# A change to a kernel

A Trainium2 kernel in Tile. Each change is traced through the code before it is run; then its result is given, and at the end why.

## The inputs

From the reference program:

~~~python
D_MODEL = 1024
BATCH = 1
SEQ = 256
DEPTH = 2
CHUNK = 64
N_META = 16
CONV_WIDTH = 31
POOL_WINDOWS = (2, 4, 8, 16)
N_POOL_GROUPS = len(POOL_WINDOWS)
POOL_GROUP = D_MODEL // N_POOL_GROUPS
D_FF = 2816
N_EXPERTS = 8
TOP_K = 2
D_FF_EXPERT = 3584
N_MIX_A = (DEPTH + 1) // 2
N_MIX_B = DEPTH // 2
N_DENSE = (DEPTH + 1) // 2
N_MOE = DEPTH // 2
RMS_EPS = 1e-6
LN_EPS = 1e-5
kernel_name = "hybrid_conv_pool_moe_encoder"
_drawn_inputs = setup_inputs
def setup_inputs(seed: int = 0) -> dict:
    key = jax.random.key(seed)
    ks = iter(jax.random.split(key, 32))
    D = D_MODEL
    def nrm(shape, fan_in):
        return jax.random.normal(next(ks), shape, jnp.float32) * (fan_in ** -0.5)
    def gain(shape):
        return 1.0 + 0.05 * jax.random.normal(next(ks), shape, jnp.float32)
    def bias(shape):
        return 0.02 * jax.random.normal(next(ks), shape, jnp.float32)
    return {
        "x": jax.random.normal(next(ks), (BATCH, SEQ, D), jnp.float32),
        "meta_tokens": jax.random.normal(next(ks), (N_META, D), jnp.float32),
        "conv_w_pw1": nrm((N_MIX_A, D, 2 * D), D),
        "conv_b_pw1": bias((N_MIX_A, 2 * D)),
        "conv_w_dw": nrm((N_MIX_A, CONV_WIDTH, D), CONV_WIDTH),
        "conv_b_dw": bias((N_MIX_A, D)),
        "conv_ln_g": gain((N_MIX_A, D)),
        "conv_ln_b": bias((N_MIX_A, D)),
        "conv_w_pw2": nrm((N_MIX_A, D, D), D),
        "conv_b_pw2": bias((N_MIX_A, D)),
        "pool_w_group": nrm((N_MIX_B, N_POOL_GROUPS, POOL_GROUP, POOL_GROUP), POOL_GROUP),
        "pool_scale": gain((N_MIX_B, D)),
        "ffn_w_gate": nrm((N_DENSE, D, D_FF), D),
        "ffn_w_up": nrm((N_DENSE, D, D_FF), D),
        "ffn_w_down": nrm((N_DENSE, D_FF, D), D_FF),
        "moe_w_router": nrm((N_MOE, D, N_EXPERTS), D),
        "moe_w_gate": nrm((N_MOE, N_EXPERTS, D, D_FF_EXPERT), D),
        "moe_w_up": nrm((N_MOE, N_EXPERTS, D, D_FF_EXPERT), D),
        "moe_w_down": nrm((N_MOE, N_EXPERTS, D_FF_EXPERT, D), D_FF_EXPERT),
        "mix_norm_g": gain((DEPTH, D)),
        "ffn_norm_g": gain((DEPTH, D)),
        "final_norm_g": gain((D,)),
    }
def setup_inputs(seed=0):
    import zlib
    import numpy as np
    out = dict(_drawn_inputs(seed))
    spreads = {}
    factors = {'conv_ln_b': 3.159}
    for name, (base, spread) in spreads.items():
        noise = np.random.default_rng([zlib.crc32(name.encode()), seed]).standard_normal(out[name].shape)
        drawn = base * np.exp(spread * noise) if base else spread * noise
        out[name] = __import__('jax').numpy.asarray(drawn.astype(out[name].dtype))
    for name, factor in factors.items():
        out[name] = (out[name] * factor).astype(out[name].dtype)
    return out
~~~

## The kernel

This version passes the check below. Parts that the changes do not touch are left out, as marked.

~~~python
import numpy as np
import concourse.bass as bass
import concourse.tile as tile
from concourse import mybir
F32 = mybir.dt.float32
F32R = mybir.dt.float32r
I32 = mybir.dt.int32
U32 = mybir.dt.uint32
AF = mybir.ActivationFunctionType
OP = mybir.AluOpType
PSUM = bass.MemoryType.PSUM
D = 1024
SEQ = 256
META = 16
T = SEQ + META
KC = D // 128
TAPS = 31
DFF = 2816
FC = DFF // 128
FH = FC // 2
NE = 8
DFE = 3584
FT = DFE // 512
WINDOWS = (2, 4, 8, 16)
RMS_EPS = 1e-6
LN_EPS = 1e-5
RAW, RAW_BUFS = 2048, 9
UNIT, W_BUFS = 1024, 6
PE_TAPS = ((4, 7), (5, TAPS), (6, TAPS), (7, TAPS))
DG = 8
ABOUT = 5
POOL_AFTER = (2, 4, 6, 7)
COLS = {}
_o = 0
for _n, _w in (("b_pw1", 16), ("w_dw", KC * TAPS), ("b_dw", KC), ("ln_g", KC), ("ln_b", KC),
               ("b_pw2", KC), ("mix_g0", KC), ("mix_g1", KC), ("ffn_g0", KC), ("ffn_g1", KC),
               ("pool_scale", KC), ("w_router", KC * NE)):
    COLS[_n] = slice(_o, _o + _w)
    _o += _w
NSMALL = _o
class Weights:
    def __init__(self, nc, raw_pool, hi_pool, lo_pool, tiles):
        self.nc, self.raw_pool, self.hi_pool, self.lo_pool = nc, raw_pool, hi_pool, lo_pool
        self.tiles, self.units = tiles, []
        for i, (_, sizes) in enumerate(tiles):
            s = 0
            for n in sizes:
                self.units.append((i, s, n))
                s += n
        self.raw, self.done = {}, {}
        self.loaded = self.n_hi = self.n_lo = self.used = self.freed = 0
    def load(self, parts=False):
        if self.loaded == len(self.tiles):
            return
        src, sizes = self.tiles[self.loaded]
        t = self.raw_pool.tile([128, RAW], F32, name="raw")
        s = 0
        for n in sizes if parts else [sum(sizes)]:
            self.nc.sync.dma_start(t[:, s:s + n], src[:, s:s + n])
            s += n
        self.raw[self.loaded] = t
        self.loaded += 1
    def hi(self, upto=None):
        end = min(self.freed + W_BUFS, len(self.units))
        while self.n_hi < (end if upto is None else min(end, upto)):
            i, s, n = self.units[self.n_hi]
            hi = self.hi_pool.tile([128, UNIT], F32R, name="w_hi")
            lo = self.lo_pool.tile([128, UNIT], F32R, name="w_lo")
            self.nc.scalar.copy(hi[:, :n], self.raw[i][:, s:s + n])
            self.done[self.n_hi] = (hi[:, :n], lo[:, :n])
            self.n_hi += 1
    def lo(self):
        while self.n_lo < self.n_hi:
            i, s, n = self.units[self.n_lo]
            hi, lo = self.done[self.n_lo]
            self.nc.vector.tensor_sub(lo, self.raw[i][:, s:s + n], hi.bitcast(F32))
            self.n_lo += 1
            if self.n_lo == len(self.units) or self.units[self.n_lo][0] != i:
                del self.raw[i]
                self.load()
    def next(self):
        self.used += 1
        assert self.used <= self.n_lo
        return self.done.pop(self.used - 1)
    def release(self, n=1):
        self.freed += n
        self.hi()
def body(tc, xT, w_pw1, w_pw2, w_gu, w_dn, w_pool, m_gate, m_up, m_down, small, final_g, out):
    from contextlib import ExitStack
    nc = tc.nc
    PE, ACT, DVE, POOL = nc.tensor, nc.scalar, nc.vector, nc.gpsimd
    ctx = ExitStack()
    def pool(stack, name, bufs=1, **kw):
        return stack.enter_context(tc.tile_pool(name=name, bufs=bufs, reuse_waits="tile", **kw))
# ... lines 95 to 99 left out
    sm = consts.tile([128, NSMALL], F32)
    nc.scalar.dma_start(sm, small)
    def col(name, i):
        return sm[:, COLS[name]][:, i:i + 1]
    hs = ctx.enter_context(ExitStack())
    hp = pool(hs, "hp", side="right")
    dense = ctx.enter_context(ExitStack())
    act = pool(dense, "act", side="right")
    tmp = pool(dense, "tmp", 2, side="right")
    h = hp.tile([128, KC, T], F32, name="h")
    for k in range(0, KC, 2):
        nc.sync.dma_start(h[:, k:k + 2], xT[:, k:k + 2])
    tiles = []
    for j in range(KC):
        tiles.append((w_pw1[j], [1024, 1024]))
    for j in range(KC // 2):
        tiles.append((w_pw2[j], [1024, 1024]))
    for s in range(2):
        for f in range(FH):
            tiles.append((w_gu[s * FH + f], [1024, 1024]))
        for m in range(KC):
            tiles.append((w_dn[s, m], [768, 640]))
            if s == 1 and m in POOL_AFTER:
                tiles.append((w_pool[POOL_AFTER.index(m)], [512]))
    steps = [(e, f) for e in range(NE) for f in range(FT)]
    def moe_tile(w, i):
        e, f = steps[i]
        for p in range(2):
            tiles.append((w[e, f, p], [1024, 1024]))
    for i in range(len(steps)):
        moe_tile(m_gate, i)
        moe_tile(m_up, i)
        if i:
            moe_tile(m_down, i - 1)
    moe_tile(m_down, len(steps) - 1)
    W = Weights(nc, raw_pool, hi_pool, lo_pool, tiles)
    for i in range(RAW_BUFS):
        W.load(parts=i < 2)
    diff = consts.tile([128, SEQ], F32)
    POOL.iota(diff, pattern=[[1, SEQ]], base=0, channel_multiplier=-1,
              allow_small_or_imprecise_dtypes=True)
    diff_m = consts.tile([META, META], F32)
    POOL.iota(diff_m, pattern=[[1, META]], base=META, channel_multiplier=-1,
              allow_small_or_imprecise_dtypes=True)
    slots = consts.tile([128, 128], F32)
    POOL.iota(slots, pattern=[[1, 128]], base=0, channel_multiplier=0,
              allow_small_or_imprecise_dtypes=True)
    mean = consts.tile([128, 128], F32)
    DVE.memset(mean, 1.0 / D)
    avg = consts.tile([128, 128], F32)
    DVE.memset(avg, 1.0 / 128)
    neg_avg = consts.tile([128, 128], F32)
    DVE.memset(neg_avg, -1.0 / 128)
    ones = consts.tile([128, 128], F32)
    DVE.memset(ones, 1.0)
    eps = consts.tile([128, 2], F32)
    DVE.memset(eps[:, 0:1], RMS_EPS)
    DVE.memset(eps[:, 1:2], LN_EPS)
    ident = consts.tile([128, 128], F32)
    DVE.tensor_scalar(ident, diff[:, :128], 0.0, None, op0=OP.is_equal)
    before = consts.tile([128, 128], F32)
    DVE.tensor_scalar(before, diff[:, :128], 0.0, None, op0=OP.is_gt)
    wr = consts.tile([128, KC, NE], F32)
    spare = consts.tile([128, 1], F32)
    def table(func):
        ACT.activation(spare, eps[:, 0:1], func)
    def rsqrt(dst, ms, e, scratch, n, p=128):
        ev = RMS_EPS if e == 0 else LN_EPS
        s = scratch.tile([p, n], F32, name="rs_s", bufs=1)
        ACT.activation(s, ms, AF.Sqrt, bias=eps[:p, e:e + 1])
        r0 = scratch.tile([p, n], F32, name="rs_r", bufs=1)
        DVE.reciprocal(r0, s)
        t1 = scratch.tile([p, n], F32, name="rs_t", bufs=1)
        DVE.scalar_tensor_tensor(t1, r0, -0.5, r0, op0=OP.mult, op1=OP.mult)
        DVE.scalar_tensor_tensor(t1, ms, ev, t1, op0=OP.add, op1=OP.mult)
        DVE.scalar_tensor_tensor(dst, t1, 1.5, r0, op0=OP.add, op1=OP.mult)
    def mm3(ps, w, x, first, last):
        PE.matmul(ps, lhsT=w[0], rhs=x[0], start=first, stop=False)
        PE.matmul(ps, lhsT=w[0], rhs=x[1], start=False, stop=False)
        PE.matmul(ps, lhsT=w[1], rhs=x[0], start=False, stop=last)
    xh = act.tile([128, KC, T], F32R, name="xh")
    xl = act.tile([128, KC, T], F32R, name="xl")
    rstd = act.tile([128, T], F32, name="rstd")
    ssq = act.tile([128, T], F32, name="ssq")
    def split(hi, lo, src):
        ACT.copy(hi, src)
        DVE.tensor_sub(lo, src, hi.bitcast(F32))
    def scaled_hi(k, src, g):
        ACT.activation(xh[:, k], src, AF.Copy, scale=g)
    def scaled_lo(k, src, g):
        DVE.scalar_tensor_tensor(xl[:, k], src, g, xh[:, k].bitcast(F32), op0=OP.mult,
                                 op1=OP.subtract)
    def blocks(w, n):
        return [t.rearrange("p (k m) -> p k m", k=n) for t in w]
    def column(psum, behind, x=(xh, xl)):
        ps = psum.tile([128, T], F32, name="mm")
        wh, wl = blocks(W.next(), KC)
        for k in range(KC):
            mm3(ps, (wh[:, k], wl[:, k]), (x[0][:, k], x[1][:, k]), k == 0, k == KC - 1)
        W.release()
        behind(ps)
        W.lo()
    def square(src, **kw):
        sq = tmp.tile([128, T], F32, name="sq", bufs=3)
        ACT.activation(sq, src, AF.Square, **kw)
        return sq
    def add_square(total, m, src):
        if m == 0:
            ACT.activation(total, src, AF.Square)
        else:
            DVE.tensor_add(total, total, square(src))
    def add_mean(ps, n, x):
        PE.matmul(ps, lhsT=mean, rhs=x, start=(n == 0), stop=(n == KC - 1))
    with ExitStack() as cs:
# ... lines 214 to 218 left out
        u = cv.tile([128, KC, TAPS - 1 + T], F32, name="u")
        v = cv.tile([128, KC, T], F32, name="v")
# ... lines 221 to 228 left out
        ms = pstat.tile([128, T], F32, name="ms")
# ... lines 230 to 252 left out
        def build_diags():
            if not pe_taps:
                return
            group = pe_taps.pop(0)
            t = dg_pool.tile([128, DG, 128], F32, name="dg")
            for i, (c, j) in enumerate(group):
                ACT.activation(t[:, i], ident, AF.Copy, scale=col("w_dw", c * TAPS + j))
            diags.append((group, t))
        sig = {}
        def glu_gate(c, ps):
            if c == 0:
                W.lo()
                for k in range(KC):
                    add_mean(ms, k, v[:, k])
                rsqrt(rstd, ms, 0, tmp, T)
            a = tmp.tile([128, T], F32, name="hn")
            DVE.tensor_mul(a, ps, rstd)
            sig[c] = tmp.tile([128, T], F32, name="sig")
            ACT.activation(sig[c], a, AF.Sigmoid, bias=col("b_pw1", KC + c))
        def glu(c, ps):
            b = tmp.tile([128, T], F32, name="hn")
            DVE.tensor_mul(b, ps, rstd)
            DVE.scalar_tensor_tensor(u[:, c, TAPS - 1:], b, col("b_pw1", c), sig.pop(c), op0=OP.add,
                                     op1=OP.mult)
# ... lines 277 to 286 left out
        mu = pstat.tile([128, T], F32, name="mu")
        msq = pstat.tile([128, T], F32, name="ms")
        z0 = cv.tile([128, T], F32, name="z0")
        z = lambda c: z0 if c == ABOUT else v[:, c]
        cm, n_sum, shifted = [], [0], []
        def shift():
            while cm and done:
                c = done.pop(0)
                DVE.tensor_sub(z(c), v[:, c], cm[0])
                shifted.append((c, square(z(c))))
        def sums():
            while shifted:
                c, sq = shifted.pop(0)
                add_mean(msq, n_sum[0], sq)
                add_mean(mu, n_sum[0], z(c))
                n_sum[0] += 1
        pc = {}
        while diags:
            group, t = diags.pop(0)
            for i, (c, j) in enumerate(group):
                if j == 0:
                    pc[c] = psum.tile([128, T], F32, name="mm")
# ... lines 309 to 322 left out
            if ABOUT in done and not cm:
                cm.append(pstat.tile([128, T], F32, name="cm"))
# ... lines 325 to 336 left out
        sh = sx.tile([128, KC, T], F32R, name="sh")
        slo = sx.tile([128, KC, T], F32R, name="slo")
        d2 = tmp.tile([128, T], F32, name="hn")
        ACT.activation(d2, mu, AF.Square)
        var = tmp.tile([128, T], F32, name="sig")
# ... lines 342 to 344 left out
        dr = cv.tile([128, T], F32, name="dr")
        DVE.tensor_mul(dr, mu, rstd)
        s = None
        for k in range(KC + 1):
            prev = s
            if k < KC:
                n = tmp.tile([128, T], F32, name="hn")
                DVE.tensor_mul(n, z(k), rstd)
                DVE.tensor_sub(n, n, dr)
                s = tmp.tile([128, T], F32, name="sig")
# ... lines 355 to 357 left out
        def mixed(m, ps):
            DVE.scalar_tensor_tensor(h[:, m], ps, col("b_pw2", m), h[:, m], op0=OP.add, op1=OP.add)
            scaled_hi(m, h[:, m], col("ffn_g0", m))
            scaled_lo(m, h[:, m], col("ffn_g0", m))
            add_square(ssq, m, h[:, m])
        ws = [blocks(W.next(), KC) for _ in range(4)]
        ps4 = [psum.tile([128, T], F32, name="mm") for _ in range(4)]
# ... lines 365 to 377 left out
    y_t = po.tile([128, 2, D], F32, name="y_t")
    y_m = po.tile([META, D], F32, name="y_m")
    band = po.tile([128, 4, SEQ], F32R, name="band")
    band_m = po.tile([META, 4, META], F32R, name="band_m")
    def make_band(dst, diff, n, scratch):
        c0 = scratch.tile([n[0], n[1]], F32, name="b0", bufs=1)
        eq = scratch.tile([n[0], n[1]], F32, name="b1", bufs=1)
        DVE.tensor_scalar(eq, diff, 0.0, None, op0=OP.is_equal)
        for i, w in enumerate(WINDOWS):
            DVE.tensor_scalar(c0, diff, 0.0, 1.0 / w, op0=OP.is_ge, op1=OP.mult)
            DVE.scalar_tensor_tensor(c0, diff, float(w), c0, op0=OP.is_lt, op1=OP.mult)
            DVE.tensor_sub(dst[:, i], c0, eq)
    with ExitStack() as cs:
# ... lines 391 to 394 left out
        gh = ff.tile([128, FH, T], F32R, name="gh")
        gl = ff.tile([128, FH, T], F32R, name="gl")
        ms = pstat.tile([128, T], F32, name="ms")
        sl = {}
        def gate(s, f, ps):
            if s == 0 and f == 0:
                PE.matmul(ms, lhsT=mean, rhs=ssq, start=True, stop=True)
                rsqrt(rstd, ms, 0, tmp, T)
            a = tmp.tile([128, T], F32, name="hn")
            DVE.tensor_mul(a, ps, rstd)
            sl[f] = tmp.tile([128, T], F32, name="sig")
            ACT.activation(sl[f], a, AF.Silu)
        def up(f, ps):
            b = tmp.tile([128, T], F32, name="hn")
            DVE.tensor_mul(b, ps, rstd)
            DVE.tensor_mul(b, b, sl.pop(f))
            split(gh[:, f], gl[:, f], b)
        st = pstat.tile([128, 3], F32, name="st")
        def pool_sums():
            for b, t0, n in toks:
                PE.matmul(st[:n, b:b + 1], lhsT=ssq[:, t0:t0 + n], rhs=mean[:, 0:1], start=True,
                          stop=True)
        def pool_products(g):
            wh, wl = blocks(W.next(), 2)
            pt = ppool.tile([128, 2, 256], F32, name="pt")
            pm = ppool.tile([META, 256], F32, name="pm", bufs=1)
# ... lines 421 to 431 left out
        for s in range(2):
# ... lines 433 to 435 left out
            if s == 0:
                make_band(band, diff, (128, SEQ), ff)
                make_band(band_m, diff_m, (META, META), ff)
                for k in range(KC):
                    DVE.tensor_scalar(wr[:, k], sm[:, COLS["w_router"]][:, k * NE:(k + 1) * NE],
                                      col("ffn_g1", k), None, op0=OP.mult)
            else:
                table(AF.Sqrt)
            for m in range(KC):
                ps = psum.tile([128, T], F32, name="mm")
# ... lines 446 to 459 left out
                W.lo()
                if s == 1 and m in POOL_AFTER[:-1]:
                    pool_products(POOL_AFTER.index(m))
        pool_products(3)
        pool_sums()
        rst = po.tile([128, 3], F32, name="rst")
        for p, c in ((128, slice(0, 2)), (META, slice(2, 3))):
            rsqrt(rst[:p, c], st[:p, c], 0, ff, c.stop - c.start, p)
    res = pool(ctx, "res")
    xth = res.tile([128, 2, D], F32R, name="xth")
    xtl = res.tile([128, 2, D], F32R, name="xtl")
    rc = res.tile([128, 2, NE, 2], F32, name="rc")
    posm = res.tile([128, 2, NE], F32, name="posm")
    cnt_i = res.tile([128, 1], I32, name="cnt_i")
    rt = pool(ctx, "rt")
    with ExitStack() as cs:
        yp = pool(cs, "yp", side="right")
        psum = pool(cs, "pps", 2, space=PSUM)
        ptr = pool(cs, "ptr", 4, space=PSUM)
        pacc = pool(cs, "pacc", 1, space=PSUM)
        yh, yl = (t.rearrange("p k t -> p (k t)")[:, :2 * D].rearrange("p (b d) -> p b d", b=2)
                  for t in (xh, xl))
        ymh = yp.tile([META, D], F32R, name="ymh")
        yml = yp.tile([META, D], F32R, name="yml")
        lgT = pacc.tile([NE, SEQ], F32, name="lgT")
        tr = {}
        def weigh(d):
            d = slice(d * 512, d * 512 + 512)
            for hi, lo, src, r in ((yh[:, 0, d], yl[:, 0, d], y_t[:, 0, d], rst[:, 0:1]),
                                   (yh[:, 1, d], yl[:, 1, d], y_t[:, 1, d], rst[:, 1:2]),
                                   (ymh[:, d], yml[:, d], y_m[:, d], rst[:META, 2:3])):
                ACT.activation(hi, src, AF.Copy, scale=r)
                DVE.scalar_tensor_tensor(lo, src, r, hi.bitcast(F32), op0=OP.mult, op1=OP.subtract)
        def window(m):
            d = slice(m * 128, m * 128 + 128)
            g = m // 2
            ps = psum.tile([128, SEQ], F32, name="po")
            PE.matmul(ps, lhsT=yh[:, 0, d], rhs=band[:, g], start=True, stop=False)
            PE.matmul(ps, lhsT=yl[:, 0, d], rhs=band[:, g], start=False, stop=False)
            PE.matmul(ps[:, 128:], lhsT=yh[:, 1, d], rhs=band[:, g, :128], start=False, stop=False)
            PE.matmul(ps[:, 128:], lhsT=yl[:, 1, d], rhs=band[:, g, :128], start=False, stop=False)
            PE.matmul(ps[:, :META], lhsT=ymh[:, d], rhs=band_m[:, g], start=False, stop=False)
            PE.matmul(ps[:, :META], lhsT=yml[:, d], rhs=band_m[:, g], start=False, stop=True)
            DVE.scalar_tensor_tensor(h3[:, m], ps, col("pool_scale", m), h3[:, m],
                                     op0=OP.mult, op1=OP.add)
        def to_tokens(m):
            PE.matmul(lgT, lhsT=wr[:, m], rhs=h3[:, m], start=(m == 0), stop=(m == KC - 1))
            for t in range(2):
                if m % 4 == 0:
                    tr[t] = ptr.tile([128, 512], F32, name="tr")
                PE.transpose(tr[t][:, m % 4 * 128:(m % 4 + 1) * 128],
                             h3[:, m, t * 128:(t + 1) * 128], ident)
        def token_split(half):
            s = slice(half * 512, half * 512 + 512)
            for t in range(2):
                split(xth[:, t, s], xtl[:, t, s], tr[t])
        def token_squares(half):
            for t in range(2):
                ACT.activation(tr[t], tr[t], AF.Square, accum_out=sq4[:, half, t:t + 1])
        sq4 = rt.tile([128, 2, 2], F32, name="sq4")
        weigh(0)
# ... lines 521 to 530 left out
        lgs = rt.tile([NE, SEQ], F32, name="lgs")
        DVE.tensor_copy(lgs, lgT)
        pl = psum.tile([128, 2, NE], F32, name="po")
        for t in range(2):
            PE.transpose(pl[:, t], lgs[:, t * 128:(t + 1) * 128], ident[:NE, :NE])
        lg = rt.tile([128, 2, NE], F32, name="lg")
        DVE.tensor_copy(lg, pl)
        m8 = rt.tile([128, 2, 8], F32, name="m8")
        ix = rt.tile([128, 2, 8], U32, name="ix")
        ixf = rt.tile([128, 2, 8], F32, name="ixf")
# ... lines 541 to 544 left out
        oh = rt.tile([128, 2, 2, NE], F32, name="oh")
        sel = rt.tile([128, 2, NE], F32, name="sel")
        for t in range(2):
            for r in range(2):
                DVE.tensor_scalar(oh[:, t, r], slots[:, :NE], ixf[:, t, r:r + 1], None,
                                  op0=OP.is_equal)
        DVE.tensor_add(sel, oh[:, :, 0], oh[:, :, 1])
        pp = psum.tile([128, 3, NE], F32, name="po")
        PE.matmul(pp[:, 0], lhsT=before, rhs=sel[:, 0], start=True, stop=True)
        PE.matmul(pp[:, 1], lhsT=before, rhs=sel[:, 1], start=True, stop=False)
        PE.matmul(pp[:, 1], lhsT=ones, rhs=sel[:, 0], start=False, stop=True)
        PE.matmul(pp[:, 2], lhsT=ones, rhs=sel[:, 0], start=True, stop=False)
        PE.matmul(pp[:, 2], lhsT=ones, rhs=sel[:, 1], start=False, stop=True)
        token_split(1)
        DVE.scalar_tensor_tensor(posm, pp[:, 0:2], 1.0, sel, op0=OP.add, op1=OP.mult)
        DVE.tensor_scalar(posm, posm, -1.0, None, op0=OP.add)
        token_squares(1)
        mst = rt.tile([128, 2], F32, name="mst")
        mxc = rt.tile([128, 1], F32, name="mxc")
        DVE.reduce_max(mxc, pp[:, 2], axis=mybir.AxisListType.X)
        DVE.tensor_copy(cnt_i, mxc)
    def factors_of_tokens():
        DVE.tensor_add(mst, sq4[:, 0], sq4[:, 1])
        DVE.tensor_scalar(mst, mst, 1.0 / D, None, op0=OP.mult)
        rst = rt.tile([128, 2], F32, name="rst3")
        rsqrt(rst, mst, 0, rt, 2)
        dl = rt.tile([128, 2], F32, name="dl")
        DVE.tensor_sub(dl, m8[:, :, 1], m8[:, :, 0])
        DVE.tensor_mul(dl, dl, rst)
        ex = rt.tile([128, 2], F32, name="ex")
        ACT.activation(ex, dl, AF.Exp)
        den = rt.tile([128, 2], F32, name="den")
        DVE.tensor_scalar(den, ex, 1.0, None, op0=OP.add)
        wt = rt.tile([128, 2, 2], F32, name="wt")
        DVE.reciprocal(wt[:, :, 0], den)
        DVE.tensor_mul(wt[:, :, 1], wt[:, :, 0], ex)
        for t in range(2):
            DVE.tensor_scalar(rc[:, t, :, 0], oh[:, t, 0], wt[:, t, 0:1], None, op0=OP.mult)
            DVE.scalar_tensor_tensor(rc[:, t, :, 0], oh[:, t, 1], wt[:, t, 1:2], rc[:, t, :, 0],
                                     op0=OP.mult, op1=OP.add)
            DVE.tensor_copy(rc[:, t, :, 1], rst[:, t:t + 1].to_broadcast([128, NE]))
        table(AF.Silu)
    dense.close()
    hs.close()
    acc = pool(ctx, "acc")
    yacc = acc.tile([128, 2, D], F32, name="yacc")
    grow = acc.tile([128, D], F32, name="grow")
    nc.scalar.dma_start(grow, bass.AP(tensor=final_g.tensor, offset=final_g.offset,
                                      ap=[[0, 128], [1, D]]))
    def assign(P, e, base):
        for t in range(2):
            if base:
                DVE.tensor_scalar(P[:, t], slots, float(base), posm[:, t, e:e + 1], op0=OP.add,
                                  op1=OP.is_equal)
            else:
                DVE.tensor_scalar(P[:, t], slots, posm[:, t, e:e + 1], None, op0=OP.is_equal)
    def gather(P, e, pm, xgh, xgl, PT, cr, base):
        def features(kk):
            ps = pm.tile([128, 512], F32, name="m")
            for k in range(2):
                n = 0
                for x in (xth, xtl):
                    for t in range(2):
                        PE.matmul(ps[:, k * 128:(k + 1) * 128],
                                  lhsT=x[:, t, (kk + k) * 128:(kk + k + 1) * 128], rhs=P[:, t],
                                  start=(n == 0), stop=(n == 3))
                        n += 1
            for k in range(2):
                g = col("ffn_g1", kk + k)
                s = ps[:, k * 128:(k + 1) * 128]
                ACT.activation(xgh[:, kk + k], s, AF.Copy, scale=g)
                DVE.scalar_tensor_tensor(xgl[:, kk + k], s, g, xgh[:, kk + k].bitcast(F32),
                                         op0=OP.mult, op1=OP.subtract)
        def factors():
            ps = pm.tile([128, 512], F32, name="m")
            for t in range(2):
                PE.transpose(ps[:, t * 128:(t + 1) * 128], P[:, t].bitcast(F32), ident)
            for t in range(2):
                PE.matmul(ps[:, 256:258], lhsT=P[:, t].bitcast(F32), rhs=rc[:, t, e],
                          start=(t == 0), stop=(t == 1))
            ACT.copy(PT, ps[:, :256])
            DVE.tensor_copy(cr, ps[:, 256:258])
        return ([lambda: assign(P, e, base)]
                + [lambda kk=kk: features(kk) for kk in range(0, KC, 2)] + [factors])
    def scatter(py, PT, cr, pm, ws):
        yh = ws.tile([128, D], F32R, name="yh", bufs=1)
        yl = ws.tile([128, D], F32R, name="yl", bufs=1)
        def weigh(s):
            ACT.activation(yh[:, s], py[:, s], AF.Copy, scale=cr[:, 0:1])
            DVE.scalar_tensor_tensor(yl[:, s], py[:, s], cr[:, 0:1], yh[:, s].bitcast(F32),
                                     op0=OP.mult, op1=OP.subtract)
        def add(t, s):
            ps = pm.tile([128, 512], F32, name="m")
            PE.matmul(ps, lhsT=PT[:, t * 128:(t + 1) * 128], rhs=yh[:, s], start=True, stop=False)
            PE.matmul(ps, lhsT=PT[:, t * 128:(t + 1) * 128], rhs=yl[:, s], start=False, stop=True)
            DVE.tensor_add(yacc[:, t, s], ps, yacc[:, t, s])
        ss = [slice(0, 512), slice(512, 1024)]
        return ([lambda s=s: weigh(s) for s in ss] + [lambda: None]
                + [lambda t=t, s=s: add(t, s) for t in range(2) for s in ss])
    with ExitStack() as cs:
        ws = pool(cs, "mw", 2)
        pg_pool = pool(cs, "mpg", 2, space=PSUM)
        pu_pool = pool(cs, "mpu", 2, space=PSUM)
        py_pool = pool(cs, "mpy", 1, space=PSUM)
        pm = pool(cs, "mpm", 2, space=PSUM)
        experts, side = {}, []
        def beside():
            W.release()
            if side:
                side.pop(0)()
            W.lo()
        def start_expert(e):
            P = ws.tile([128, 2, 128], F32R, name="P")
            x = tuple(ws.tile([128, KC, 128], F32R, name=n) for n in ("xgh", "xgl"))
            PT = ws.tile([128, 256], F32R, name="PT")
            cr = ws.tile([128, 2], F32, name="cr")
            experts[e] = (*x, PT, cr)
            return gather(P, e, pm, *x, PT, cr, 0)
        def project(ps, e, mid=None):
            xgh, xgl = experts[e][:2]
            for k in range(KC):
                if k % 2 == 0:
                    wh, wl = blocks(W.next(), 2)
                if k == 4 and mid:
                    mid()
                PE.matmul(ps, lhsT=xgh[:, k], rhs=wh[:, k % 2], start=(k == 0), stop=False)
                PE.matmul(ps, lhsT=xgl[:, k], rhs=wh[:, k % 2], start=False, stop=False)
                PE.matmul(ps, lhsT=xgh[:, k], rhs=wl[:, k % 2], start=False, stop=(k == KC - 1))
                if k % 2 and k < KC - 1:
                    beside()
        def flip(h_t):
            ps = pm.tile([128, 512], F32, name="m")
            for j in range(4):
                PE.transpose(ps[:, j * 128:(j + 1) * 128], h_t[:, j * 128:(j + 1) * 128], ident)
            hh = ws.tile([128, 512], F32R, name="hh")
            hl = ws.tile([128, 512], F32R, name="hl")
            split(hh, hl, ps)
            return hh, hl
        def down(py, hh, hl, f, half_done=None):
            for i in range(8):
                s, j = divmod(i, 4)
                if j % 2 == 0:
                    wh, wl = blocks(W.next(), 2)
                a, b = hh[:, j * 128:(j + 1) * 128], hl[:, j * 128:(j + 1) * 128]
                ps = py[:, s * 512:(s + 1) * 512]
                first, last = f == 0 and j == 0, f == FT - 1 and j == 3
                PE.matmul(ps, lhsT=a, rhs=wh[:, j % 2], start=first, stop=False)
                PE.matmul(ps, lhsT=b, rhs=wh[:, j % 2], start=False, stop=False)
                PE.matmul(ps, lhsT=a, rhs=wl[:, j % 2], start=False, stop=last)
                if j % 2:
                    beside()
                if last and half_done:
                    half_done(s)
        pieces = start_expert(0)
        for piece in pieces[:-1]:
            piece()
        factors_of_tokens()
        pieces[-1]()
        for t in range(2):
            side.append(lambda t=t: DVE.tensor_add(yacc[:, t], xth[:, t].bitcast(F32),
                                                   xtl[:, t].bitcast(F32)))
        prev = py = None
        last_T = []
        for e, f in steps:
            pg = pg_pool.tile([128, 512], F32, name="pg")
            hT = []
            project(pg, e, (lambda: hT.extend(flip(prev[0]))) if prev else None)
            cr = experts[e][3]
            sl = ws.tile([128, 512], F32, name="sl")
            W.release()
            ACT.activation(sl, pg, AF.Silu, scale=cr[:, 1:2])
            W.lo()
            pu = pu_pool.tile([128, 512], F32, name="pu")
            project(pu, e)
            ht = ws.tile([128, 512], F32, name="ht")
            W.release()
            DVE.scalar_tensor_tensor(ht, pu, cr[:, 1:2], sl, op0=OP.mult, op1=OP.mult)
            W.lo()
            if f == FT - 3 and e + 1 < NE:
                side += start_expert(e + 1)
            if prev:
                pe, pf = prev[1]
                if pf == 0:
                    py = py_pool.tile([128, D], F32, name="py")
                if (e, f) == steps[-1]:
                    side.append(lambda: last_T.extend(flip(ht)))
                down(py, *hT, pf)
                if pf == FT - 1:
                    side += scatter(py, *experts.pop(pe)[2:], pm, ws)
            prev = (ht, (e, f))
        pieces = scatter(py, *experts.pop(NE - 1)[2:], pm, ws)
        def half_done(s):
            pieces[s]()
            for t in range(2):
                pieces[3 + 2 * t + s]()
        table(AF.Sqrt)
        down(py, *last_T, FT - 1, half_done)
    count = nc.values_load(cnt_i[0:1, 0:1], min_val=0, max_val=SEQ,
                           skip_runtime_bounds_check_because="a count of the SEQ tokens")
    with tc.If(count > 128), ExitStack() as cs:
        ws = pool(cs, "ow")
        wp = pool(cs, "owt", 2)
        pm = pool(cs, "opm", 2, space=PSUM)
        py_pool = pool(cs, "opy", space=PSUM)
        for e in range(NE):
            P = ws.tile([128, 2, 128], F32R, name="P")
            xg = ws.tile([128, KC, 128], F32, name="xg")
            xgh = ws.tile([128, KC, 128], F32R, name="xgh")
            xgl = ws.tile([128, KC, 128], F32R, name="xgl")
            PT = ws.tile([128, 256], F32R, name="PT")
            cr = ws.tile([128, 2], F32, name="cr")
            for piece in gather(P, e, pm, xgh, xgl, PT, cr, 128):
                piece()
            DVE.tensor_add(xg, xgh.bitcast(F32), xgl.bitcast(F32))
            py = py_pool.tile([128, D], F32, name="py")
            for f in range(FT):
                prod = []
                for src in (m_gate, m_up):
                    ps = pm.tile([128, 512], F32, name="p")
                    for k in range(KC):
                        if k % 4 == 0:
                            w = wp.tile([128, 2048], F32, name="w")
                            nc.sync.dma_start(w, src[e, f, k // 4])
                        PE.matmul(ps, lhsT=xg[:, k], rhs=w[:, k % 4 * 512:(k % 4 + 1) * 512],
                                  start=(k == 0), stop=(k == KC - 1))
                    prod.append(ps)
                sl = ws.tile([128, 512], F32, name="sl")
                ACT.activation(sl, prod[0], AF.Silu, scale=cr[:, 1:2])
                ht = ws.tile([128, 512], F32, name="ht")
                DVE.scalar_tensor_tensor(ht, prod[1], cr[:, 1:2], sl, op0=OP.mult, op1=OP.mult)
                ps = pm.tile([128, 512], F32, name="m")
                for j in range(4):
                    PE.transpose(ps[:, j * 128:(j + 1) * 128], ht[:, j * 128:(j + 1) * 128], ident)
                hT = ws.tile([128, 512], F32, name="hT")
                ACT.copy(hT, ps)
                for s in range(2):
                    w = wp.tile([128, 2048], F32, name="w")
                    nc.sync.dma_start(w, m_down[e, f, s])
                    for j in range(4):
                        PE.matmul(py[:, s * 512:(s + 1) * 512], lhsT=hT[:, j * 128:(j + 1) * 128],
                                  rhs=w[:, j * 512:(j + 1) * 512], start=(f == 0 and j == 0),
                                  stop=(f == FT - 1 and j == 3))
            for piece in scatter(py, PT, cr, pm, ws):
                piece()
    with ExitStack() as cs:
        fp = pool(cs, "fin", 2)
        sq = fp.tile([128, 2], F32, name="sq", bufs=1)
        for t in range(2):
            o = fp.tile([128, D], F32, name="o")
            ACT.activation(o, yacc[:, t], AF.Square, accum_out=sq[:, t:t + 1])
        DVE.tensor_scalar(sq, sq, 1.0 / D, None, op0=OP.mult)
        r = fp.tile([128, 2], F32, name="r", bufs=1)
        rsqrt(r, sq, 0, fp, 2)
        for t in range(2):
            o = fp.tile([128, D], F32, name="o")
            DVE.scalar_tensor_tensor(o, yacc[:, t], r[:, t:t + 1], grow, op0=OP.mult, op1=OP.mult)
            (nc.sync, nc.scalar)[t].dma_start(out[t * 128:(t + 1) * 128], o)
    ctx.close()
def layout(i):
    c = np.ascontiguousarray
    chunks = lambda a: c(a.reshape(-1, 128).T)
    x = np.concatenate([i["meta_tokens"], i["x"][0]], axis=0)
    a = {}
    a["xT"] = c(x.reshape(T, KC, 128).transpose(2, 1, 0))
    w = i["conv_w_pw1"][0].reshape(KC, 128, 2, KC, 128)
    a["w_pw1"] = c(w[:, :, ::-1].transpose(3, 1, 2, 0, 4)).reshape(KC, 128, 2048)
    w = i["conv_w_pw2"][0].reshape(KC, 128, KC // 2, 2, 128)
    a["w_pw2"] = c(w.transpose(2, 1, 3, 0, 4)).reshape(KC // 2, 128, 2048)
    w = np.stack([i["ffn_w_gate"][0], i["ffn_w_up"][0]], axis=1).reshape(KC, 128, 2, FC, 128)
    a["w_gu"] = c(w.transpose(3, 1, 2, 0, 4)).reshape(FC, 128, 2048)
    w = i["ffn_w_down"][0].reshape(2, FH, 128, KC, 128)
    a["w_dn"] = c(w.transpose(0, 3, 2, 1, 4)).reshape(2, KC, 128, FH * 128)
    w = i["pool_w_group"][0].reshape(4, 2, 128, 256)
    a["w_pool"] = c(w.transpose(0, 2, 1, 3)).reshape(4, 128, 512)
    for n, s in (("m_gate", "moe_w_gate"), ("m_up", "moe_w_up")):
        w = i[s][0].reshape(NE, 2, KC // 2, 128, FT, 512)
        a[n] = c(w.transpose(0, 4, 1, 3, 2, 5)).reshape(NE, FT, 2, 128, 2048)
    w = i["moe_w_down"][0].reshape(NE, FT, 4, 128, 2, 512)
    a["m_down"] = c(w.transpose(0, 1, 4, 3, 2, 5)).reshape(NE, FT, 2, 128, 2048)
    dw = i["conv_w_dw"][0].reshape(TAPS, KC, 128).transpose(2, 1, 0).reshape(128, KC * TAPS)
    wr = i["moe_w_router"][0].reshape(KC, 128, NE).transpose(1, 0, 2).reshape(128, KC * NE)
    parts = {"b_pw1": chunks(i["conv_b_pw1"][0]), "w_dw": dw, "b_dw": chunks(i["conv_b_dw"][0]),
             "ln_g": chunks(i["conv_ln_g"][0]), "ln_b": chunks(i["conv_ln_b"][0]),
             "b_pw2": chunks(i["conv_b_pw2"][0]), "mix_g0": chunks(i["mix_norm_g"][0]),
             "mix_g1": chunks(i["mix_norm_g"][1]), "ffn_g0": chunks(i["ffn_norm_g"][0]),
             "ffn_g1": chunks(i["ffn_norm_g"][1]), "pool_scale": chunks(i["pool_scale"][0]),
             "w_router": wr}
    a["small"] = c(np.concatenate([parts[n] for n in COLS], axis=1))
    a["final_g"] = c(i["final_norm_g"])
    return a
def kernel(**inputs):
    import concourse.bacc as bacc
    from concourse.bass_utils import run_bass_kernel_spmd
    nc = bacc.Bacc("TRN2", target_bir_lowering=False, num_devices=1)
    arrays = layout({n: np.asarray(v) for n, v in inputs.items()})
    aps = {n: nc.dram_tensor(n, a.shape, mybir.dt.from_np(a.dtype), kind="ExternalInput").ap()
           for n, a in arrays.items()}
    out = nc.dram_tensor("out_0", (SEQ, D), F32, kind="ExternalOutput").ap()
    with tile.TileContext(nc) as tc:
        body(tc, out=out, **aps)
    r = run_bass_kernel_spmd(nc, [arrays], core_ids=[0])
    return r.results[0]["out_0"].reshape(1, SEQ, D)
~~~

## The check

Each version is built for the chip and then run in the instruction-level simulator with its race detector on. The run must end, and the outputs must be finite and agree with the reference within bounds. A version can fail by a data race, a semaphore race, a deadlock, NaN or inf, wrong values, a read of memory that it has not written, or a refusal by the build. The simulator fills memory that was never written with NaN and refuses most reads of bytes that still belong to an earlier tile. Tile gives a tile its slot at its first write; tiles of one tag take their slots in the order in which the code first writes them, while other ready work may be reordered; a deadlock over slots is found when the kernel is built. The race detector takes semaphore waits and drains, with what follows from them, as order. Queue order serves between TensorE's matmuls and transposes, except in the row-tile case below; on another engine it does not order a compute instruction's write after an earlier compute instruction's read, whatever the distance. It also counts as data races, when nothing orders them, two engines on one PSUM bank and 32-partition quadrant, reads included; two matmuls from different row tiles of one tiling mode into one bank and quadrant; and two Pool instructions in which different Q7 cores both read or both write the same 16 partitions, the cores being counted from each operand's start partition. A wait on an engine's compute instruction covers its earlier compute instructions. Most reads of SBUF or PSUM bytes last written under another tensor's name are refused, padding included.

## Change 1, to the kernel above

~~~diff
--- before.py
+++ after.py
@@ -29,6 +29,7 @@
 PE_TAPS = ((4, 7), (5, TAPS), (6, TAPS), (7, TAPS))
 DG = 8
 ABOUT = 5
+SECOND_AT = (4, 1)
 POOL_AFTER = (2, 4, 6, 7)
 COLS = {}
 _o = 0
@@ -695,6 +696,46 @@
                     beside()
                 if last and half_done:
                     half_done(s)
+        def second_groups():
+            count = nc.values_load(cnt_i[0:1, 0:1], min_val=0, max_val=SEQ,
+                                   skip_runtime_bounds_check_because="a count of the SEQ tokens")
+            with tc.If(count > 128), ExitStack() as cs:
+                wp = pool(cs, "ow", 3)
+                def products(ps, xs, src, first=True, last=True):
+                    w = wp.tile([128, 512], F32, name="w")
+                    nc.sync.dma_start(w, src)
+                    for i, x in enumerate(xs):
+                        PE.matmul(ps, lhsT=x.bitcast(F32), rhs=w, start=first and i == 0,
+                                  stop=last and i == len(xs) - 1)
+                for e in range(NE):
+                    P = ws.tile([128, 2, 128], F32R, name="P")
+                    x = [ws.tile([128, KC, 128], F32R, name=n) for n in ("xgh", "xgl")]
+                    PT = ws.tile([128, 256], F32R, name="PT")
+                    cr = ws.tile([128, 2], F32, name="cr")
+                    for piece in gather(P, e, pm, *x, PT, cr, 128):
+                        piece()
+                    py = py_pool.tile([128, D], F32, name="py")
+                    for f in range(FT):
+                        pg = pg_pool.tile([128, 512], F32, name="pg")
+                        pu = pu_pool.tile([128, 512], F32, name="pu")
+                        for src, ps in ((m_gate, pg), (m_up, pu)):
+                            for k in range(KC):
+                                p, i = divmod(k, KC // 2)
+                                products(ps, [t[:, k] for t in x],
+                                         src[e, f, p, :, i * 512:(i + 1) * 512], k == 0, k == KC - 1)
+                        sl = ws.tile([128, 512], F32, name="sl")
+                        ACT.activation(sl, pg, AF.Silu, scale=cr[:, 1:2])
+                        ht = ws.tile([128, 512], F32, name="ht")
+                        DVE.scalar_tensor_tensor(ht, pu, cr[:, 1:2], sl, op0=OP.mult, op1=OP.mult)
+                        hT = flip(ht)
+                        for s in range(2):
+                            for j in range(4):
+                                products(py[:, s * 512:(s + 1) * 512],
+                                         [t[:, j * 128:(j + 1) * 128] for t in hT],
+                                         m_down[e, f, s, :, j * 512:(j + 1) * 512],
+                                         f == 0 and j == 0, f == FT - 1 and j == 3)
+                    for piece in scatter(py, PT, cr, pm, ws):
+                        piece()
         pieces = start_expert(0)
         for piece in pieces[:-1]:
             piece()
@@ -724,81 +765,39 @@
                 side += start_expert(e + 1)
             if prev:
                 pe, pf = prev[1]
+                if (e, f) == SECOND_AT:
+                    while side:
+                        side.pop(0)()
+                    second_groups()
                 if pf == 0:
                     py = py_pool.tile([128, D], F32, name="py")
                 if (e, f) == steps[-1]:
-                    side.append(lambda: last_T.extend(flip(ht)))
+                    table(AF.Sqrt)
+                    side += [lambda: None, lambda: None, lambda: last_T.extend(flip(ht))]
                 down(py, *hT, pf)
                 if pf == FT - 1:
                     side += scatter(py, *experts.pop(pe)[2:], pm, ws)
             prev = (ht, (e, f))
         pieces = scatter(py, *experts.pop(NE - 1)[2:], pm, ws)
+        sq = ws.tile([128, 2, 2], F32, name="sq", bufs=1)
+        r = ws.tile([128, 2], F32, name="r", bufs=1)
+        o = [ws.tile([128, D], F32, name="o", tag="xgh") for _ in range(2)]
         def half_done(s):
             pieces[s]()
+            c = slice(s * 512, s * 512 + 512)
             for t in range(2):
                 pieces[3 + 2 * t + s]()
-        table(AF.Sqrt)
+                ACT.activation(o[t][:, c], yacc[:, t, c], AF.Square, accum_out=sq[:, s, t:t + 1])
         down(py, *last_T, FT - 1, half_done)
-    count = nc.values_load(cnt_i[0:1, 0:1], min_val=0, max_val=SEQ,
-                           skip_runtime_bounds_check_because="a count of the SEQ tokens")
-    with tc.If(count > 128), ExitStack() as cs:
-        ws = pool(cs, "ow")
-        wp = pool(cs, "owt", 2)
-        pm = pool(cs, "opm", 2, space=PSUM)
-        py_pool = pool(cs, "opy", space=PSUM)
-        for e in range(NE):
-            P = ws.tile([128, 2, 128], F32R, name="P")
-            xg = ws.tile([128, KC, 128], F32, name="xg")
-            xgh = ws.tile([128, KC, 128], F32R, name="xgh")
-            xgl = ws.tile([128, KC, 128], F32R, name="xgl")
-            PT = ws.tile([128, 256], F32R, name="PT")
-            cr = ws.tile([128, 2], F32, name="cr")
-            for piece in gather(P, e, pm, xgh, xgl, PT, cr, 128):
-                piece()
-            DVE.tensor_add(xg, xgh.bitcast(F32), xgl.bitcast(F32))
-            py = py_pool.tile([128, D], F32, name="py")
-            for f in range(FT):
-                prod = []
-                for src in (m_gate, m_up):
-                    ps = pm.tile([128, 512], F32, name="p")
-                    for k in range(KC):
-                        if k % 4 == 0:
-                            w = wp.tile([128, 2048], F32, name="w")
-                            nc.sync.dma_start(w, src[e, f, k // 4])
-                        PE.matmul(ps, lhsT=xg[:, k], rhs=w[:, k % 4 * 512:(k % 4 + 1) * 512],
-                                  start=(k == 0), stop=(k == KC - 1))
-                    prod.append(ps)
-                sl = ws.tile([128, 512], F32, name="sl")
-                ACT.activation(sl, prod[0], AF.Silu, scale=cr[:, 1:2])
-                ht = ws.tile([128, 512], F32, name="ht")
-                DVE.scalar_tensor_tensor(ht, prod[1], cr[:, 1:2], sl, op0=OP.mult, op1=OP.mult)
-                ps = pm.tile([128, 512], F32, name="m")
-                for j in range(4):
-                    PE.transpose(ps[:, j * 128:(j + 1) * 128], ht[:, j * 128:(j + 1) * 128], ident)
-                hT = ws.tile([128, 512], F32, name="hT")
-                ACT.copy(hT, ps)
-                for s in range(2):
-                    w = wp.tile([128, 2048], F32, name="w")
-                    nc.sync.dma_start(w, m_down[e, f, s])
-                    for j in range(4):
-                        PE.matmul(py[:, s * 512:(s + 1) * 512], lhsT=hT[:, j * 128:(j + 1) * 128],
-                                  rhs=w[:, j * 512:(j + 1) * 512], start=(f == 0 and j == 0),
-                                  stop=(f == FT - 1 and j == 3))
-            for piece in scatter(py, PT, cr, pm, ws):
-                piece()
-    with ExitStack() as cs:
-        fp = pool(cs, "fin", 2)
-        sq = fp.tile([128, 2], F32, name="sq", bufs=1)
+        DVE.tensor_add(sq[:, 0], sq[:, 0], sq[:, 1])
+        DVE.tensor_scalar(sq[:, 0], sq[:, 0], 1.0 / D, None, op0=OP.mult)
+        rsqrt(r, sq[:, 0], 0, ws, 2)
         for t in range(2):
-            o = fp.tile([128, D], F32, name="o")
-            ACT.activation(o, yacc[:, t], AF.Square, accum_out=sq[:, t:t + 1])
-        DVE.tensor_scalar(sq, sq, 1.0 / D, None, op0=OP.mult)
-        r = fp.tile([128, 2], F32, name="r", bufs=1)
-        rsqrt(r, sq, 0, fp, 2)
-        for t in range(2):
-            o = fp.tile([128, D], F32, name="o")
-            DVE.scalar_tensor_tensor(o, yacc[:, t], r[:, t:t + 1], grow, op0=OP.mult, op1=OP.mult)
-            (nc.sync, nc.scalar)[t].dma_start(out[t * 128:(t + 1) * 128], o)
+            for s in range(2):
+                c = slice(s * 512, s * 512 + 512)
+                DVE.scalar_tensor_tensor(o[t][:, c], yacc[:, t, c], r[:, t:t + 1], grow[:, c],
+                                         op0=OP.mult, op1=OP.mult)
+                (nc.sync, nc.scalar)[s].dma_start(out[t * 128:(t + 1) * 128, c], o[t][:, c])
     ctx.close()
 def layout(i):
     c = np.ascontiguousarray
~~~

### Trace

1. The diff, hunk by hunk.
   - `SECOND_AT = (4, 1)`: a new constant.
   - `second_groups()`: `values_load`, then `tc.If(count > 128)`. It opens SBUF pool "ow" (3 x [128, 512] F32) and takes the main loop's tags P, xgh, xgl, PT, cr, sl, ht, hh, hl, yh and yl, plus PSUM tags m, pg, pu and py.
   - In the loop at (4, 1): `side` is emptied and `second_groups()` is called before `py` of expert 4.
   - At the last step: `table(AF.Sqrt)` comes earlier, and the flip of the last `ht` sits behind two empty pieces.
   - Tail: `sq`, `r` and two `o` tiles (tag "xgh") live in `ws`. Squares are taken per half in `half_done`, and output goes per half.
   - Removed: the final If with pools ow, owt, opm and opy, and pool "fin".

2. Does `side` hold work that still needs py at (4, 1)? At (4, 0), prev is (3, 6). After `down`, `side += scatter(py, *experts.pop(pe)[2:], pm, ws)` adds 2 + 1 + 4 = 7 pieces. Each `project` calls `beside` after k = 1, 3, 5, so two projects at (4, 1) pop six. `while side: side.pop(0)()` runs the seventh, `add(1, second half)`. Expert 3 is therefore fully scattered in code order before the If, and py, PT, cr, yh and yl are released by those readers. The direct pop does not call `W.release`, so the weight counts are not shifted.

3. Slots inside the If, tag by tag, two slots unless stated.
   - xgh, xgl, PT, cr: expert 4 holds one; expert 3's is free (last projection at (3, 6), scatter in step 2). Expert 5's `start_expert` comes at f = 4.
   - P: expert 4's gather ended earlier, so both are free.
   - ht: `ht` of (4, 1) holds one, for the next step's flip. `ht` of (4, 0) was read by the flip in this step's first project.
   - hh, hl: `hT` of (4, 0) holds one until the `down` after the If; the other is free.
   - sl: consumed by the product into `ht`. pg, pu, m: their readers precede.
   - yh, yl, py: one slot, free.

4. Can eight groups run on one free xgh slot? Trip 0 takes expert 3's old slot; its last reader is the gate and up matmuls at f = 6. Trip 1 needs a slot while expert 4 keeps its own. Slots come from a pool of free ones rather than a strict alternation, so trip 1 takes trip 0's released slot, and likewise through trip 7. A strict ring would wait on expert 4, whose projections follow the If, and would lock. The scheduler's stated rule, "allocate slots from free pool", closes this.

5. The flip inside: `hT = flip(ht)` takes one hh and one hl per f. Trip f + 1 waits for trip f's down products, which precede it in code. No circular wait. "w" rotates through three slots, each read directly after its DMA.

6. PSUM: mpg 2 + mpu 2 + mpy 2 (4 KiB) + mpm 2 = 8 banks, unchanged. In `products`, `first and i == 0` starts only at k = 0 with xgh, and the last stop is at k = 7 with xgl. For `py`, each 512-column half is its own bank and starts only at f = 0, j = 0. The Trainium skill's PSUM page says one starting matmul clears a whole 2 KiB bank's bits on its quadrants; no second group opens in either bank before its sum ends.

7. Addressing. `src[e, f, p, :, i*512:(i+1)*512]` with `divmod(k, 4)`: k = 0 gives (0, 0), k = 5 gives (1, 1), k = 7 gives (1, 3). `layout` puts [NE, FT, 2, 128, 4, 512] there. `m_down[e, f, s, :, j*512...]` matches [NE, FT, 2, 128, 4, 512]. Both matmul operands are F32: `x.bitcast(F32)` and `w`. Adding xgh and xgl products replaces the former `xg` sum. `yacc` was initialised by pieces popped during step (0, 0), so the adds have a base. Position 128 onward reaches `assign` through base 128.

8. Space, per partition in bytes, with the stated 32-byte padding and the pools whose tiles are printed.
   - raw 9 x 8192 = 73728; hi and lo 2 x 6 x 4096 = 49152.
   - consts 1600 + 1024 + 64 + 512 + 2048 + 32 + 512 + 512 + 256 + 32 = 6592.
   - res 16384 + 128 + 64 + 32 = 16608; rt about 1824; acc 12288.
   - mw: P 2048, xgh 8192, xgl 8192, PT 2048, cr 64, yh and yl 8192, hh, hl, sl, ht 16384 = 45120; new sq, r, rs_s, rs_r, rs_t add 160.
   - ow 6144.
   
   The total is 211616 against about 208 KiB, leaving about 1,200. Left-out lines 95 to 99 and 541 to 544 could add a little, and a few lines of `po` are unseen; that pool's tiles are used only before `dense.close()`.

9. Is a late tag in `ws` legal after "ow" was stacked on it? `factors_of_tokens` makes `rst3` and `dl` in `rt` after acc and mw are open, so sizes are settled after tracing. "ow" is last in and first out.

10. Branch not taken: does any later line read bytes written only in the If? Expert 4's tiles are untouched. `py` of expert 4 is taken after the If and first written with `first` at f = 0, j = 0. The only shared result is `yacc`, written before. `cnt_i` lives in `res` and is written by `DVE.tensor_copy(cnt_i, mxc)` in the routing phase.

11. Last step: prev is (7, 5), and `side` gets [none, none, flip]. `down` calls `beside` at i = 1, 3, 5, 7, so the flip runs at the third call and `last_T` is filled before the final `down`. hh then holds two tiles, its limit. The Silu of (7, 6) precedes `table(AF.Sqrt)`; only Copy and Square follow before Sqrt.

12. Tail. `o[0]` and `o[1]` need both xgh slots; expert 7's xgh is last read by `project(pu, e)` at (7, 6), before `half_done(0)`. Both are 4096 bytes, equal to xgh. `pieces[3 + 2*t + s]` gives 3, 5 for s = 0 and 4, 6 for s = 1, so each square follows its own add. The four `sq` columns are all written before `DVE.tensor_add(sq[:, 0], sq[:, 0], sq[:, 1])`. The final products overwrite each `o` half after its square; same tiles, so the tracked dependency orders them. The two DMAs per t cover disjoint columns of `out`.

13. Weighing. No certain fault was found. The riskiest new access is expert 4's xgh kept alive across eight allocations of its tag, closed by free-slot allocation together with `while side: side.pop(0)()`. The residual doubts are the margin of about 1,200 bytes and pools shared across the If boundary. The forecast is that the version passes.

Verdict before the run: it passes the check (chance of passing: 77 in 100).

### Result

The version deadlocked.

~~~text
DeadlockException: Deadlock detected!
Tile xgh_9002 (needed by I-8997, BassTileConditionalBlock from kernel.py::702) is waiting for a slot of tag 'xgh' (without tag= or offset=, a tile's tag is its name) of pool 'mw' (bufs=2); only 1 of that tag's slots is held (by xgh_8315), but this control-flow block can't start until as many are free as its body uses.
If the tiles on a line above must be live at the same time, raise bufs= for their tag or give some of them another tag.
  line 842, in kernel: with tile.TileContext(nc) as tc:
~~~

## Trying a fix

The message: the If body cannot start until `mw` has as many free `xgh` slots as the body uses, while `xgh_8315`, necessarily expert 4's, holds one of two. Step 4 counted one free slot as enough for eight successive tiles. The body's per-expert `x = [ws.tile(...)]` makes it use both, and expert 4's tile is released only by projections after the If, which wait for it. The same slip is at `xgl`, `PT` and `cr`; at `ht`, where (4, 1)'s tile awaits the next flip; and at `hh` and `hl`, where `hT` of (4, 0) awaits `down`. The body must use one slot of each. Taking each tile once and rewriting it does that without added space. A later call, up to (5, 0), meets expert 4's `py`, whose pool has one slot.

~~~diff
--- before.py
+++ after.py
@@ -674,10 +674,9 @@
                 if k % 2 and k < KC - 1:
                     beside()
-        def flip(h_t):
+        def flip(h_t, to=None):
             ps = pm.tile([128, 512], F32, name="m")
             for j in range(4):
                 PE.transpose(ps[:, j * 128:(j + 1) * 128], h_t[:, j * 128:(j + 1) * 128], ident)
-            hh = ws.tile([128, 512], F32R, name="hh")
-            hl = ws.tile([128, 512], F32R, name="hl")
+            hh, hl = to or [ws.tile([128, 512], F32R, name=n) for n in ("hh", "hl")]
             split(hh, hl, ps)
             return hh, hl
@@ -708,9 +707,11 @@
                         PE.matmul(ps, lhsT=x.bitcast(F32), rhs=w, start=first and i == 0,
                                   stop=last and i == len(xs) - 1)
+                x = [ws.tile([128, KC, 128], F32R, name=n) for n in ("xgh", "xgl")]
+                PT = ws.tile([128, 256], F32R, name="PT")
+                cr = ws.tile([128, 2], F32, name="cr")
+                ht = ws.tile([128, 512], F32, name="ht")
+                to = [ws.tile([128, 512], F32R, name=n) for n in ("hh", "hl")]
                 for e in range(NE):
                     P = ws.tile([128, 2, 128], F32R, name="P")
-                    x = [ws.tile([128, KC, 128], F32R, name=n) for n in ("xgh", "xgl")]
-                    PT = ws.tile([128, 256], F32R, name="PT")
-                    cr = ws.tile([128, 2], F32, name="cr")
                     for piece in gather(P, e, pm, *x, PT, cr, 128):
                         piece()
@@ -726,7 +727,6 @@
                         sl = ws.tile([128, 512], F32, name="sl")
                         ACT.activation(sl, pg, AF.Silu, scale=cr[:, 1:2])
-                        ht = ws.tile([128, 512], F32, name="ht")
                         DVE.scalar_tensor_tensor(ht, pu, cr[:, 1:2], sl, op0=OP.mult, op1=OP.mult)
-                        hT = flip(ht)
+                        hT = flip(ht, to)
                         for s in range(2):
                             for j in range(4):
~~~

The body now names one tile each of `xgh`, `xgl`, `PT`, `cr`, `ht`, `hh` and `hl`, so one held slot of two leaves enough. `P`, `sl`, `pg`, `pu`, `m`, `yh`, `yl` and `py` have no holder across the If. Each reused tile is rewritten whole, and tracked dependencies order each write after earlier reads. Space is unchanged. The remaining risks are the narrow SBUF margin and a second fault in the tail that the deadlock hid; a pass is more likely. Chance of passing: 77 in 100.

The patched version passed the check.

The run confirms that using one slot each of the reused tags lets the block be placed, and that the tail hid no second fault; the patched version was not run on a chip. It tested all the hunks together, so those for `ht`, `hh` and `hl` are not proven needed. The patch cures the fault for the check. It leaves each of the seven reused tags a single buffer inside the taken branch; `P`, `sl`, `pg`, `pu`, `m` and `w` keep theirs. The message also offers more `bufs` or other tags, at a cost in space, so the try's "must use one slot of each" holds only where neither is given.

## Why change 1 failed

The deciding rule comes from the message: a control-flow block is placed as one unit, and "can't start until as many are free as its body uses". Slots that become free between trips inside the block do not count towards its start. A tile that the block does not use, and whose last reader stands behind the block in the code and waits for it, therefore has to fit beside the block's whole demand for that tag.

The first kernel's If came after the loop and had pools of its own, so no tile of the main loop held a slot that its body asked for.

On a chip. The build stops while the instructions are being ordered, so no program exists and nothing reaches a chip.

The trace in hindsight. Step 4 went wrong. It asked the right question, whether eight groups can run beside expert 4's live tile, but assumed allocation trip by trip, as in straight-line code. It came near the lock in "A strict ring would wait on expert 4", but the rule it set against that, a pool of free slots, does not settle when a conditional block may start.

The printed code showed the conflict: the allocation stands in `for e in range(NE)` under `tc.If`, `ws` has two buffers, and `experts[4]` is read after `second_groups()`.

Step 3 accepted one free slot for `xgl`, `PT`, `cr`, `ht`, `hh` and `hl` on the same basis, and step 5 saw "No circular wait" by treating `flip` trip by trip. Step 13 named this place as the riskiest and closed it with the same assumption. The space total in step 8 recounts correctly.

To carry over. When a conditional block allocates under tags that the code around it also uses, compare, for each such tag with another tile live across the block, its slots with what the whole body uses plus what stays live across the block. A fresh tile in each trip does not lower that demand here, even if each is released before the next; one set of tiles rewritten in every trip does.
